# A change to a kernel

A Trainium2 kernel in raw Bass. Each change is traced through the code before it is run; then its result is given, and at the end why.

## The inputs

From the reference program:

~~~python
D_MODEL = 2048
BATCH = 1
SEQ = 256
DEPTH = 1
D_MIX = D_MODEL
D_RWKV = D_MIX // 2
RWKV_HEAD = 64
RWKV_HEADS = D_RWKV // RWKV_HEAD
D_POOL = D_MIX - D_RWKV
POOL_WINDOWS = (2, 4, 8, 16)
N_POOL_GROUPS = len(POOL_WINDOWS)
POOL_GROUP = D_POOL // N_POOL_GROUPS
DECAY_LORA = max(32, int(round(1.8 * D_RWKV ** 0.5 / 32)) * 32)
AAA_LORA = max(32, int(round(1.8 * D_RWKV ** 0.5 / 32)) * 32)
GATE_LORA = max(32, int(round(0.6 * D_RWKV ** 0.8 / 32)) * 32)
RWKV_SPLITS = (D_RWKV, 2 * D_RWKV, 3 * D_RWKV, 3 * D_RWKV + DECAY_LORA, 3 * D_RWKV + DECAY_LORA + AAA_LORA)
N_RWKV_COLS = 3 * D_RWKV + DECAY_LORA + AAA_LORA + GATE_LORA
D_IN = N_RWKV_COLS + D_POOL
D_FF = ((8 * D_MODEL // 3 + 255) // 256) * 256
CONV_WIDTH = 3
N_MOD = 6
RMS_EPS = 1e-6
GN_EPS = 64e-5
L2_EPS = 1e-12
D_CONV = D_MODEL // 2
N_HEADS = 16
N_KV_HEADS = 4
HEAD_DIM = 64
D_ATTN = N_HEADS * HEAD_DIM
D_KV = N_KV_HEADS * HEAD_DIM
WINDOW = 128
BLOCK = 128
ROPE_THETA = 10000.0
EPS = 1e-6
def setup_inputs(seed=0):
    out = dict(first_inputs(seed))
    for name, value in second_inputs(seed + 1).items():
        if name != "x":
            out[name + "_2"] = value
    return out
def setup_inputs(seed=0):
    import zlib
    import numpy as np
    out = dict(_drawn_inputs(seed))
    spreads = {}
    factors = {'a0': 3.887,
     'ln_x_w': 3.633,
     'ln_x_b': 8.0,
     'pool_b': 8.0,
     'conv_b': 7.147,
     'norm_mix_g_2': 2.962,
     'b_gate_2': 8.0,
     'sink_logits_2': 64.0,
     'norm_ffn_g_2': 14.03,
     'ffn_conv_b_2': 13.757,
     'norm_final_g_2': 7.875}
    for name, (base, spread) in spreads.items():
        noise = np.random.default_rng([zlib.crc32(name.encode()), seed]).standard_normal(out[name].shape)
        drawn = base * np.exp(spread * noise) if base else spread * noise
        out[name] = jnp.asarray(drawn.astype(out[name].dtype))
    for name, factor in factors.items():
        out[name] = (out[name] * factor).astype(out[name].dtype)
    return out
~~~

## The kernel

This version passes the check below. Parts that the changes do not touch are left out, as marked.

~~~python
from contextlib import ExitStack
import concourse.bass as bass
from concourse import mybir
ALU = mybir.AluOpType
ACT = mybir.ActivationFunctionType
AX = mybir.AxisListType
F32 = mybir.dt.float32
F32R = mybir.dt.float32r
P = 128
T = 256
DM = 2048
KT = DM // P
HEAD = 64
DR = DM // 2
NR = DR // P
DFF = 5632
NF = DFF // P
# ... lines 18 to 20 left out
CH = 64
CHUNK = 2048
HALF = CHUNK // 2
RING = 4
# ... lines 25 to 33 left out
ADA0 = 2 * KT
# ... lines 35 to 39 left out
FIRST_CHUNK = {}
_n = 0
for _name, _count in PHASES:
    FIRST_CHUNK[_name] = _n
    _n += _count
N_WEIGHT_CHUNKS = _n
def raw_order():
    w = FIRST_CHUNK["wkv"]
    order = [("w", c) for c in range(w + 2)]
# ... lines 49 to 58 left out
ORDER = [("first", r) for r in range(ADA0)] + raw_order()
N_RAW = len(ORDER)
PLACE = [r for r, (what, _) in enumerate(ORDER) if what == "w"]
ADA_PLACE = [r for r, (what, _) in enumerate(ORDER) if what == "ada"]
LAST_ADA = ADA_PLACE[-1]
RAW = [6 * KT + c for c in range(N_WEIGHT_CHUNKS)]
def source(r):
    what, n = ORDER[r]
    if what != "w":
        return n if what == "first" else ADA0 + n
    w = n - FIRST_CHUNK["wkv"]
    if 8 <= w < 8 * NGROUP:
        s, m = divmod(w - 8, 6)
        w = 8 * (s + 1) + m if s + 1 < NGROUP else 8 * (m // 2 + 1) + 6 + m % 2
    return RAW[FIRST_CHUNK["wkv"] + w]
TILES = {"lora": 3, "wkv": 32, "wout": 16, "up1": 88, "down1": 16, "qkv": 12, "cvb": 24, "gates": 32, "ao": 32,
         "mix": 16, "up2": 88, "down2": 16}
FIRST_TILE = {}
_n = 0
for _name, _ in PHASES:
    FIRST_TILE[_name] = _n
    _n += TILES[_name]
HALVES = {"lora": 2, "wkv": 2, "up1": 2, "qkv": 2, "cvb": 2, "gates": 2, "ao": 1, "up2": 2}
# ... lines 82 to 101 left out
def quarters(s, n, part):
    if s == SEGMENTS - 1:
        return [2 * n + part] if n < SEG_HALVES else []
    first = n + n // 2
# ... lines 106 to 114 left out
def tile_at(s, n):
    if s == 0:
        return n // 2 if n % 2 else None
    if s == SEGMENTS - 1:
        return n // 2 - 1 if n % 2 == 0 and 2 <= n <= 12 else None
# ... lines 120 to 126 stand in the diff
            return ctx.enter_context(nc.sbuf_tensor(name, shape, dt))
        def sem(name):
            return ctx.enter_context(nc.semaphore(name))
        raw = sb("raw", [P, RING, KT, P])
        whi = sb("whi", [P, RING, KT // 2, P], F32R)
        wlo = sb("wlo", [P, RING, KT // 2, P], F32R)
        act2 = sb("act2", [P, KT, 2, T], F32R)
# ... lines 134 to 138 left out
        gs = sb("gs", [P, 2, KT])
# ... lines 140 to 145 left out
        rstd = sb("rstd", [P, T])
        wssq = sb("wssq", [P, T])
        yb = sb("yb", [P, 4, T])
        ft = sb("ft", [P, 2, T])
        joined = sb("joined", [P, 2, T])
        small = sb("small", [P, 32])
        base = -(-nc.sbuf_base // 32) * 32
        end = nc.sbuf_usable_end
# ... lines 154 to 205 left out
        qkv = att("qkv", [P, 12, T])
# ... lines 207 to 228 left out
        bank = [ctx.enter_context(nc.psum_tensor(f"bank{n}", [P, 512], F32)) for n in range(8)]
        aux, ada = bank[2], bank[3]
        work = bank[4:8]
        raw_full = [sem(f"raw_full{n}") for n in range(RING)]
# ... lines 233 to 236 left out
        hi_ready, lo_ready, half_used, tile_sum = sem("hi_ready"), sem("lo_ready"), sem("half_used"), sem("tile_sum")
        token_shifted, tapped, opened, gate_ready = sem("token_shifted"), sem("tapped"), sem("opened"), sem("gate_ready")
# ... lines 239 to 245 left out
        dve_chain, pool_chain = sem("dve_chain"), sem("pool_chain")
# ... lines 247 to 256 left out
        mean_sum, centred, var_in, var_sum, gn_std, gn_out, mixed = (
            sem("mean_sum"), sem("centred"), sem("var_in"), sem("var_sum"), sem("gn_std"), sem("gn_out"), sem("mixed"))
        pool_z, pool_mm, pool_out = sem("pool_z"), sem("pool_mm"), sem("pool_out")
        rot_mm, roped, vt_mm, vt_ready = sem("rot_mm"), sem("roped"), sem("vt_mm"), sem("vt_ready")
        score_mm, masked, shifted, expd, divided = sem("score_mm"), sem("masked"), sem("shifted"), sem("expd"), sem("divided")
        av_mm, av_ready = sem("av_mm"), sem("av_ready")
        kk_half, kk_raw, normed_y, convolved = sem("kk_half"), sem("kk_raw"), sem("normed_y"), sem("convolved")
# ... lines 264 to 276 stand in the diff
        def small_half(t):
            return tile_bank(t)[:, T:2 * T]
        def pcol(name, n, count=1):
            return par[:, bass.ds(PCOL[name] + n, count)] if not isinstance(n, int) else par[:, PCOL[name] + n:PCOL[name] + n + count]
        def one(t, n):
            if isinstance(n, int):
                return t[:, n]
            return t[:, bass.ds(n, 1)].rearrange("p o n -> p (o n)")
        def col(t, n):
            return t[:, n:n + 1] if isinstance(n, int) else t[:, bass.ds(n, 1)]
# ... lines 287 to 294 left out
        def make_chain(eng, counter):
            now = {"n": 0, "i": 0, "per": 0, "due": 0}
            def link(ins):
                now["n"] += 1
                ins.then_inc(counter, 1)
                eng.wait_ge(counter, now["n"] + now["per"] * now["i"])
            def enter(i, start, per):
                now["due"] = now["n"] + per
                now["n"] -= per * start
                now["i"], now["per"] = i, per
            def leave(start, times):
                per = now["per"]
                now["n"] += per * start
                assert now["n"] == now["due"], f"{now['n'] - now['due']} links more in the loop's body than said"
                now["n"] += per * (times - 1)
                now["i"], now["per"] = 0, 0
            return link, enter, leave
        block = ctx.enter_context(nc.Block())
        @block.sync
        def _(sp):
            sp.dma_start(par[:], param_in).then_inc(par_loaded, 16)
# ... lines 316 to 334 stand in the diff
            for r in range(2, RING):
                load((r, 0, 0))
            with sp.Fori(1, ADA0 // RING) as i:
                for q in range(RING):
                    sp.wait_ge(ada_used, RING * i + (q - 3))
                    load((q, i, RING))
            def freed(r):
                what, n = ORDER[r]
                if what == "w":
# ... lines 344 to 365 stand in the diff
            sp.wait_ge(out_stored, 16 * 4)
        @block.tensor
        def _(pe):
            def product(k, i, dh, t, blocks, pair, starts, stops, ready=None):
                pe.wait_ge(lo_ready, k + 1 + dh * i)
                mm = blocks_product(k, t, blocks, pair, starts, stops, ready)
                mm.then_inc(half_used, 1)
            def blocks_product(k, t, blocks, pair, starts, stops, ready=None):
                for n, (b, kt) in enumerate(blocks):
                    if ready is not None:
                        pe.wait_ge(a_ready, ready + kt + 1)
                    wh, wl = whi[:, k % RING, b], wlo[:, k % RING, b]
                    last = n == len(blocks) - 1
                    nc.tensor.matmul(tile_bank(t), wh, flat(pair[:, kt]), start=starts and n == 0, stop=False)
                    mm = nc.tensor.matmul(small_half(t), wl, pair[:, kt, 0], start=False, stop=stops and last)
                return mm
# ... lines 382 to 396 stand in the diff
                    pe.wait_ge(lo_ready, k + 1)
                    for n in range(4 * (half // 2), 4 * (half // 2) + 4):
# ... lines 399 to 405 stand in the diff
                kt = n % KT
                pe.wait_ge(raw_full[r % RING], 16 * (r // RING + 1))
                if kt == 0 and n // KT:
                    pe.wait_ge(ada_copied, n // KT)
                src = raw[:, r % RING].rearrange("p k n -> p (k n)")
# ... lines 411 to 455 left out
            def lora_gate(j):
                pe.wait_ge(lora_out, 12 if j < 2 else 16)
                for p in range(2):
                    d = (2 * j + p) * P
                    dst = work[j % 4][:, p * T:(p + 1) * T]
# ... lines 461 to 467 left out
            def products_step(g):
                hold(prep_done, g + 1)
                for m in range(8):
                    q, p, hh = m // 4, m // 2 % 2, m % 2
                    rows = slice(64 * q, 64 * q + 64)
                    for e in range(2):
                        c = 2 * hh + e
                        for w in range(2):
                            dst = work[m // 2][64 * e:64 * e + 64, (m % 2) * 256 + w * 128:(m % 2) * 256 + w * 128 + 128]
# ... lines 477 to 481 left out
            def turn_step(g):
                pe.wait_ge(products_masked, 4 * g + 4)
                hold(token_shifted, LORA_CHUNKS + 6 + 6 * g)
                for n in range(12):
# ... lines 486 to 488 left out
                    src = vraw[:, p, cols] if w == 2 else bk[:, p, w, cols]
# ... lines 490 to 542 left out
            def u_step(g, c):
# ... lines 544 to 549 left out
                for m, p, q, ph in heads:
                    at = (2 * p + q) * CH
                    src = av[e:e + 64, 0, 2 * p + q] if c == 0 else rs[e:e + 64, 2 * p + q]
# ... lines 553 to 565 left out
            def y_step(g, c):
# ... lines 567 to 572 left out
                for p in range(2):
# ... lines 574 to 576 left out
                    for values in (None, us):
                        for m, _, q, ph in heads[2 * p:2 * p + 2]:
                            rows = slice(64 * q, 64 * q + 64)
                            dst = work[3][rows, p * T + c * CH:p * T + (c + 1) * CH]
# ... lines 581 to 606 left out
            def recurrence_step(n, g):
                first = {0: (products_step, ()), 1: (z_step, (0,)), 2: (t_step, (1,)), 3: (t_step, (2,)),
# ... lines 609 to 615 left out
                for part, steps in ((0, first), (1, then)):
                    if n in steps:
                        step, more = steps[n]
# ... lines 619 to 689 left out
            def loop(phase, body, times, fill, first=0):
                with pe.Fori(first, times) as i:
                    for n in range(2 * body):
                        full_half(phase, n, i, body, fill)
            def down(phase, which):
                def body(i):
                    for j in range(4):
                        t = FIRST_TILE[phase] + j
                        tile_wait(t, i, 4)
                        for c in range(3):
                            if j == 0:
                                pe.wait_ge(ff_ready, which * NF + min(DKT * c + DKT, NF))
                            k0 = 2 * (FIRST_CHUNK[phase] + 3 * j + c)
                            n = min(NF - DKT * c, DKT)
                            product(k0, i, 24, t, [(b, DKT * c + b) for b in range(8)], ff2, c == 0, False)
                            product(k0 + 1, i, 24, t, [(b - 8, DKT * c + b) for b in range(8, n)], ff2,
# ... lines 706 to 719 stand in the diff
            for p in range(2):
                mm = nc.tensor.matmul(work[0][:, p * T:(p + 1) * T], rot, qkv[:, 8 + p], start=True, stop=True)
            mm.then_inc(rot_mm, 1)
# ... lines 723 to 727 left out
            def attend(n, i, kv):
                j = 4 * kv + i
                if n == 0:
                    pe.wait_ge(roped, j + 2)
                    nc.tensor.matmul(work[0][:, 0:T], rot, one(qkv, 4 * kv + i), start=True, stop=True).then_inc(rot_mm, 1)
# ... lines 733 to 760 left out
            for kv in range(2):
                def body(i, kv=kv):
                    for n in range(8):
                        full_half("gates", 32 * kv + n, i, 4)
                        attend(n, i, kv)
# ... lines 766 to 771 left out
            with pe.Fori(0, 4) as i:
                for n in range(8):
                    k = 2 * FIRST_CHUNK["ao"] + n
                    t = FIRST_TILE["ao"] + n
                    tile_wait(t, i, 8)
                    pair = ya2 if n % 2 == 0 else oa2
# ... lines 778 to 784 stand in the diff
        @block.scalar
        def _(act):
            def cut_hi(k, i=0, dh=0, dr=0):
                if isinstance(i, int) and k + dh * i >= 2 * N_WEIGHT_CHUNKS:
                    return
                r = PLACE[k // 2] if k // 2 < N_WEIGHT_CHUNKS else N_RAW + k // 2 - N_WEIGHT_CHUNKS
                act.wait_ge(raw_full[r % RING], 16 * (r // RING + 1) + 16 * (dr // RING) * i)
                if k >= RING:
                    act.wait_ge(half_used, k - RING + 1 + dh * i)
                nc.scalar.activation(whi[:, k % RING], raw[:, r % RING, 8 * (k % 2):8 * (k % 2) + 8], ACT.Copy)\
                    .then_inc(hi_ready, 1)
            def lead(phase, n, i, body, dr=None):
                cut_hi(2 * FIRST_CHUNK[phase] + n + 3, i, 2 * body, body if dr is None else dr)
            def done(phase, n, i, body):
                act.wait_ge(half_used, 2 * FIRST_CHUNK[phase] + n + 1 + 2 * body * i)
# ... lines 800 to 810 stand in the diff
                            nc.scalar.activation(one(ahi, 4 * i + q), yb[:, q], ACT.Copy).then_inc(ahi_ready, 1)
# ... lines 812 to 817 stand in the diff
                    act.wait_ge(ssq_ready, 16 * s + ct + step * i)
                nc.scalar.activation(ft[:, ct % 2], source, ACT.Square).then_inc(sq_ready, 1)
            act.wait_ge(par_loaded, 16)
            nc.scalar.activation(crep[:], par[:, 0:KT].unsqueeze(2).to_broadcast([P, KT, 32]), ACT.Silu).then_inc(crep_ready, 1)
# ... lines 822 to 828 left out
            def copy_ada(n):
                act.wait_ge(ada_used, KT * (n + 1))
# ... lines 831 to 839 left out
            for n in range(2 * LORA_CHUNKS):
                lead("lora", n, 0, 0)
                if n % 2 == 1:
                    j = n // 2
                    act.wait_ge(tile_sum, j + 1)
                    nc.scalar.activation(lora_x[:, j], joined[:, j % 2], ACT.Identity, scale=om_mu[:, j:j + 1]).then_inc(scaled, 1)
# ... lines 846 to 850 left out
            def lora_decay(j):
                act.wait_ge(lora_mm, j + 1)
                for w, (dst, bias) in enumerate(((mix, "w0"), (aa, "a0"))):
                    for p in range(2):
                        nc.scalar.activation(dst[:, 2 * j + p], work[2 * (j % 2) + w][:, p * T:(p + 1) * T], ACT.Sigmoid,
                                             bias=pcol(bias, 2 * j + p)).then_inc(lora_out, 1)
            def shifted_tile(s, m):
# ... lines 858 to 861 left out
                dst = (kraw, rraw, vraw)[m // 2][:, m % 2]
# ... lines 863 to 919 left out
            def pool_outputs(j):
                act.wait_ge(pool_mm, j + 1)
                for d in range(2):
                    nc.scalar.activation(mix[:, NR + 2 * j + d], work[j % 3][:, d * T:(d + 1) * T], ACT.Identity,
                                         scale=pcol("pool_scale", 2 * j + d), bias=pbs[:, 2 * j + d:2 * j + d + 1])\
# ... lines 925 to 927 left out
            def segment(s):
                g, last = s - 1, s == SEGMENTS - 1
                for n in range(17):
# ... lines 931 to 955 left out
                    if s and n == 12:
                        variance_in(g)
                        if last:
                            act.wait_ge(half_used, READ_BEFORE["mixed"])
                            act.wait_ge(mixed, NGROUP - 1)
# ... lines 961 to 974 left out
            act.wait_ge(mixed, NGROUP)
# ... lines 976 to 987 left out
            def residual_square(phase, name, j, i):
                act.wait_ge(tile_sum, FIRST_TILE[phase] + j + 1 + 4 * i)
# ... lines 990 to 1001 left out
            def up(phase, conv, bias, tap, which):
                def tap_tile(j, i):
                    act.wait_ge(tile_sum, FIRST_TILE[phase] + j + 1 + 4 * i)
                    nc.scalar.activation(yb[:, j], joined[:, j % 2], ACT.Identity, scale=pcol(conv, 3 * j + tap + 12 * i),
                                         bias=pcol(bias, j + 4 * i)).then_inc(scaled, 1)
                def silu(p, i):
                    act.wait_ge(tapped, 2 * which * NF + 2 * p + 2 + 4 * i)
                    nc.scalar.activation(yb[:, 2 * p + 1], yb[:, 2 * p + 1], ACT.Silu).then_inc(silu_ready, 1)
# ... lines 1010 to 1032 stand in the diff
                high(1, 21)
            def down(phase, name):
                def body(i):
                    for j in range(4):
                        for n in range(6 * j, 6 * j + 6):
                            lead(phase, n, i, 12)
                        residual_square(phase, name, j, i)
                with act.Fori(0, 3) as i:
                    body(i)
# ... lines 1042 to 1056 stand in the diff
                    lead("cvb", n, i, 12)
                    if n % 6 == 5:
                        act.wait_ge(opened, n // 6 + 1 + 4 * i)
                        nc.scalar.activation(one(yahi, n // 6 + 4 * i), ft[:, (n // 6) % 2], ACT.Copy).then_inc(yahi_ready, 1)
# ... lines 1061 to 1082 left out
            for kv in range(2):
                def body(i, kv=kv):
                    for n in range(8):
                        cut_hi(2 * FIRST_CHUNK["gates"] + 32 * kv + n + 3, i, 8, 4)
                        if n % 2 == 1:
                            j = 16 * kv + n // 2
                            act.wait_ge(tile_sum, FIRST_TILE["gates"] + j + 1 + 4 * i)
                            nc.scalar.activation(one(gates, j + 4 * i), one(gates, j + 4 * i), ACT.Sigmoid,
                                                 bias=pcol("b_gate", j + 4 * i)).then_inc(gate_ready, 1)
                        attend(n, i, kv)
# ... lines 1093 to 1096 left out
            act.wait_ge(half_used, READ_BEFORE["gmix"])
            with act.Fori(0, 4) as i:
                for n in range(8):
                    lead("ao", n, i, 4)
                    if n % 2 == 1:
                        act.wait_ge(merged, n // 2 + 1 + 4 * i)
# ... lines 1103 to 1109 stand in the diff
            for q in range(1, 4, 2):
                act.wait_ge(xnew, KT + q + 1)
                act.dma_start(out[:, 4 * q:4 * q + 4], x[:, 4 * q:4 * q + 4]).then_inc(out_stored, 16)
        @block.vector
        def _(dve):
            link, enter, leave = make_chain(dve, dve_chain)
            def cut_lo(k, i=0, dh=0, dr=0):
                if isinstance(i, int) and k + dh * i >= 2 * N_WEIGHT_CHUNKS:
                    return
                r = PLACE[k // 2] if k // 2 < N_WEIGHT_CHUNKS else N_RAW + k // 2 - N_WEIGHT_CHUNKS
                dve.wait_ge(hi_ready, k + 1 + dh * i)
                nc.vector.tensor_tensor(wlo[:, k % RING], raw[:, r % RING, 8 * (k % 2):8 * (k % 2) + 8],
                                        whi[:, k % RING].bitcast(F32), ALU.subtract).then_inc(lo_ready, 1)
            def lead(phase, n, i, body, dr=None):
# ... lines 1124 to 1137 stand in the diff
                    if not (isinstance(i, int) and i == 0):
                        dve.wait_ge(a_ready, 16 * f + q + 1 + 4 * i - 4)
                    nc.vector.scalar_tensor_tensor(out=yb[:, q], in0=one(x, q + 4 * i), scalar=scale(q + 4 * i), in1=rstd[:],
                                                   op0=ALU.mult, op1=ALU.mult).then_inc(normed, 1)
                def low_tile(q, i):
                    dve.wait_ge(normed, 16 * u + q + 1 + 4 * i)
                    dve.wait_ge(ahi_ready, 16 * f + q + 1 + 4 * i)
                    nc.vector.scalar_tensor_tensor(out=one(alo, q + 4 * i), in0=yb[:, q],
                                                   scalar=0.0 if shift is None else col(mod[:, shift], q + 4 * i),
                                                   in1=one(ahi, q + 4 * i).bitcast(F32), op0=ALU.add, op1=ALU.subtract)\
                        .then_inc(a_ready, 1)
                def four(i):
                    normed_tile(0, i)
                    normed_tile(1, i)
                    for q in range(4):
                        if q < 2:
# ... lines 1154 to 1161 stand in the diff
            nc.vector.tensor_tensor(pbs[:], pcol("pool_b", 0, NR), pcol("pool_scale", 0, NR), ALU.mult).then_inc(derived, 1)
            dve.wait_ge(derived, 3)
            def mod_columns(n):
                dve.wait_ge(ada_turned, n + 1)
                src = aux[:, :].rearrange("p (b g r) -> p g b r", b=4, g=4)[:, :, :, 0]
                dst = mod[:, n].rearrange("p (g b) -> p g b", g=4)
                bias = pcol("b_ada", KT * n, KT).rearrange("p (g b) -> p g b", g=4)
                nc.vector.tensor_tensor(dst, src, bias, ALU.add).then_inc(mod_ready, 1)
            def norm_scale(n, which, name):
                dve.wait_ge(mod_ready, which + 1)
# ... lines 1172 to 1189 left out
            def preparation(n, i):
# ... lines 1191 to 1199 left out
                if n == 4 + 2 * late:
                    dve.wait_ge(token_shifted, LORA_CHUNKS + 2 + 6 * i)
                    nc.vector.tensor_scalar(kk[:, 0], kraw[:, 0], pcol("k_k", 2 * i), None, ALU.mult).then_inc(kk_half, 1)
                    dve.wait_ge(kk_half, i + 1)
                    nc.vector.tensor_scalar(kk[:, 1], kraw[:, 1], pcol("k_k", 2 * i + 1), None, ALU.mult).then_inc(kk_raw, 1)
# ... lines 1205 to 1341 left out
            def joined_tile(s, m):
                t = FIRST_TILE["wkv"] + wkv_tile(s, m)
                pooled = m - 6 if s == 0 else m + 2
                kept_whole = s == SEGMENTS - 1 or m >= 6
                dve.wait_ge(half_used, 2 * FIRST_CHUNK["wkv"] + 2 * wkv_tile(s, m) + 2)
                halves = tile_bank(t).rearrange("p (h t) -> p t h", h=2)
                nc.vector.tensor_reduce(mix[:, NR + pooled] if kept_whole else joined[:, t % 2], halves, AX.X, ALU.add)\
                    .then_inc(tile_sum, 1)
# ... lines 1350 to 1355 left out
            def segment(s):
                last = s == SEGMENTS - 1
                for n in range(17):
# ... lines 1359 to 1382 left out
                    elif n == 13:
                        dve.wait_ge(mixed, NGROUP - 1)
                        mixed_low(0, 4, 0)
            def mixed_low(first, count, at):
                dve.wait_ge(ahi_ready, 16 * FILLS.index("mixed") + at + count)
                nc.vector.tensor_tensor(alo[:, first:first + count], mix[:, first:first + count],
                                        ahi[:, first:first + count].bitcast(F32), ALU.subtract).then_inc(a_ready, count)
# ... lines 1390 to 1396 left out
            dve.wait_ge(mixed, NGROUP)
            mixed_low(6, 2, 14)
            def residual_tile(phase, j, i, scale):
                t = FIRST_TILE[phase] + j
                dst = one(x, j + 4 * i)
# ... lines 1402 to 1423 left out
            def up(phase, conv, taps, which):
                def gate(p, i):
                    dve.wait_ge(silu_ready, which * NF + p + 1 + 2 * i)
                    nc.vector.tensor_tensor(ft[:, p], yb[:, 2 * p + 1], yb[:, 2 * p], ALU.mult).then_inc(gated, 1)
                def low(p, i):
                    dve.wait_ge(ffhi_ready, which * NF + p + 1 + 2 * i)
                    nc.vector.tensor_tensor(one(fflo, p + 2 * i), ft[:, p], one(ffhi, p + 2 * i).bitcast(F32),
                                            ALU.subtract).then_inc(ff_ready, 1)
                def taps_of(j, i):
                    dve.wait_ge(scaled, SCALED[phase] + j + 1 + 4 * i)
                    for m, (tap, back) in enumerate(taps):
                        dst, src = (slice(back, T), slice(0, T - back)) if back > 0 else (slice(0, T + back), slice(-back, T))
                        ins = nc.vector.scalar_tensor_tensor(out=yb[:, j, dst], in0=joined[:, j % 2, src],
                                                             scalar=pcol(conv, 3 * j + tap + 12 * i), in1=yb[:, j, dst],
                                                             op0=ALU.mult, op1=ALU.add)
# ... lines 1439 to 1466 stand in the diff
            def down(phase, scale):
                def body(i):
                    for j in range(4):
                        for n in range(6 * j, 6 * j + 6):
                            lead(phase, n, i, 12)
                        done(phase, 6 * j + 5, i, 12)
                        residual_tile(phase, j, i, scale)
                with dve.Fori(0, 3) as i:
                    enter(i, 0, 4)
                    body(i)
                    leave(0, 3)
                body(3)
            def scaled_x(name, kt):
                nc.vector.scalar_tensor_tensor(out=x[:, kt], in0=x[:, kt], scalar=pcol(name, kt), in1=rstd[:],
# ... lines 1481 to 1487 stand in the diff
            link(nc.vector.tensor_tensor(gs[:, 0], pcol("norm_f_g", 0, KT), pcol("norm_mix_g", 0, KT), ALU.mult))
            dve.wait_ge(derived, 5)
            dve.sem_inc(constants, 1)
# ... lines 1491 to 1504 stand in the diff
                    lead("cvb", n, i, 12)
                    j = n // 6
                    t = FIRST_TILE["cvb"] + n // 2
                    if n % 2 == 1:
                        join(yb[:, 0] if n % 6 == 1 else yb[:, 3], "cvb", n // 2, i, 12)
# ... lines 1510 to 1525 left out
            def rope(dst, src, turned_bank):
                link(nc.vector.tensor_tensor(turned_rot, turned_bank, sin, ALU.mult))
                link(nc.vector.tensor_tensor(dst, src, cos, ALU.mult))
                nc.vector.tensor_tensor(dst, dst, turned_rot, ALU.add).then_inc(roped, 1)
# ... lines 1530 to 1572 left out
            for kv in range(2):
                def body(i, kv=kv):
                    for n in range(8):
                        cut_lo(2 * FIRST_CHUNK["gates"] + 32 * kv + n + 2, i, 8, 4)
                        if n % 2 == 1:
                            j = 16 * kv + n // 2
                            join(one(gates, j + 4 * i), "gates", j, i, 4)
                        attend(n, i, kv)
# ... lines 1581 to 1586 left out
            dve.wait_ge(gate_ready, 2 * KT)
            with dve.Fori(0, 4) as i:
# ... lines 1589 to 1599 left out
                        nc.vector.tensor_tensor(ft[:, part], yb[:, 2 * part], yb[:, 2 * part + 1], ALU.add).then_inc(merged, 1)
                        dve.wait_ge(ahi_ready, 16 * FILLS.index("gmix") + n // 2 + 1 + 4 * i)
                        nc.vector.tensor_tensor(one(alo, ct), ft[:, part], one(ahi, ct).bitcast(F32), ALU.subtract).then_inc(a_ready, 1)
# ... lines 1603 to 1609 stand in the diff
            dve.wait_ge(weighed, KT)
            for q in range(4):
                nc.vector.tensor_tensor(x[:, 4 * q:4 * q + 4], x[:, 4 * q:4 * q + 4],
                                        rstd[:].unsqueeze(1).to_broadcast([P, 4, T]), ALU.mult).then_inc(xnew, 1)
        @block.gpsimd
        def _(pool):
            link, enter, leave = make_chain(pool, pool_chain)
# ... lines 1617 to 1651 left out
            for j in range(NPOOL):
                last_tile = wkv_tile(0, 7) if j == 0 else wkv_tile(SEGMENTS - 1, 2 * j - 1)
                pool.wait_ge(tile_sum, FIRST_TILE["wkv"] + last_tile + 1)
                u = mix[:, NR + 2 * j:NR + 2 * j + 2]
                link(nc.gpsimd.tensor_copy(pad_a[:, :, 16:16 + T], u))
                src, dst = pad_a, pad_b
                for level in range(j + 1):
                    step = 1 << level
                    link(nc.gpsimd.tensor_tensor(dst[:, :, 16:16 + T], src[:, :, 16:16 + T], src[:, :, 16 - step:16 + T - step], ALU.add))
                    src, dst = dst, src
                link(nc.gpsimd.tensor_tensor(dst[:, :, 16:16 + T], src[:, :, 16:16 + T],
                                             pool_inv[:, j].unsqueeze(1).to_broadcast([P, 2, T]), ALU.mult))
                nc.gpsimd.tensor_tensor(u, dst[:, :, 16:16 + T], u, ALU.subtract).then_inc(pool_z, 1)
# ... lines 1665 to 1689 left out
def _constants():
# ... lines 1691 to 1700 left out
    half = HEAD // 2
# ... lines 1702 to 1712 left out
def kernel(**inputs):
# ... lines 1714 to 1719 left out
    low = 3 * DR
# ... lines 1721 to 1725 left out
    order = [h for j in range(NR) for h in ((j, j + 4) if j < 4 else (j + 4, j + 8))]
# ... lines 1727 to 1732 left out
    up1, up2 = _chunks(a["w_up"][0]), _chunks(a["ffn_w_up_2"][0])
    wa = _chunks(np.concatenate([a["w_out_a_2"][0], a["w_o_attn_2"][0][cols]], 0))
    stream = np.empty((N_RAW, 128, CHUNK), f)
# ... lines 1736 to 1770 left out
        "norm_ffn_g": _columns(a["norm_ffn_g_2"]), "conv2_w": taps(a["ffn_conv_w_2"][0], True),
# ... lines 1772 to 1791 left out
~~~

## The check

Each version is built for the chip and then run in the instruction-level simulator with its race detector on. The run must end, and the outputs must be finite and agree with the reference within bounds. A version can fail by a data race, a semaphore race, a deadlock, NaN or inf, wrong values, a read of memory that it has not written, or a refusal by the build. The simulator fills memory that was never written with NaN and refuses most reads of bytes that still belong to an earlier tile.

## Change 1, to the kernel above

~~~diff
--- before.py
+++ after.py
@@ -120,7 +120,7 @@
     return {2: 0, 5: 1, 8: 2, 10: 3, 13: 4, 16: 5}.get(n)
 def wkv_tile(s, m):
     return m if s == 0 else OPEN_HALVES // 2 + (s - 1) * SEG_HALVES // 2 + m
-WOUT_ORDER = (0, 1, 2, 3, 8, 9, 10, 11, 12, 13, 14, 15, 4, 5, 6, 7)
+FOUR_ORDER = {"wout": (0, 1, 2, 3, 8, 9, 10, 11, 12, 13, 14, 15, 4, 5, 6, 7), "up1": range(KT), "qkv": range(KT), "up2": range(KT)}
 def blocks_program(nc, stream, x_in, param_in, lora_in, pool_w_in, pool_inv_in, res_in, wkv_in, att_in, out):
     with ExitStack() as ctx:
         def sb(name, shape, dt=F32):
@@ -264,13 +264,15 @@
         yahi_ready, ya_ready, merged = sem("yahi_ready"), sem("ya_ready"), sem("merged")
         pt_mm, pt_ready, o_mm, oahi_ready, oa_ready = sem("pt_mm"), sem("pt_ready"), sem("o_mm"), sem("oahi_ready"), sem("oa_ready")
         def tile_bank(t):
+            if isinstance(t, tuple):
+                return bank[((0, 1, 3, 7) if t[0] == "wout" else (4, 5, 6, 7))[t[1]]][:, :]
             for phase in ("up1", "up2"):
                 n = t - FIRST_TILE[phase]
                 if 0 <= n < TILES[phase]:
                     return bank[(0, 1, 4, 5)[n % 4]][:, :]
             n = t - FIRST_TILE["wout"]
             if 0 <= n < TILES["wout"]:
-                return bank[(0, 1, 3, 7)[n] if n < 4 else (4, 5, 0, 1)[n % 4]][:, :]
+                return bank[(0, 1, 3, 7)[n % 4]][:, :]
             return bank[t % 2][:, :]
         def large_half(t):
             return tile_bank(t)[:, 0:T]
@@ -316,19 +318,20 @@
             sp.dma_start(res[:], res_in).then_inc(res_loaded, 16)
             def load(r):
                 static, i, per = r
-                four = static - PLACE[FIRST_CHUNK["wout"]]
-                if 0 <= four < 4:
-                    first, kt = RAW[FIRST_CHUNK["wout"]], WOUT_ORDER[4 * four]
-                    src = stream[first:first + 4, :, kt * P:(kt + 4) * P].rearrange("j p n -> p j n")
-                    dst = raw[:, static % RING].rearrange("p (j k) n -> p j (k n)", j=4)
-                    sp.dma_start(dst, src).then_inc(raw_full[static % RING], 16)
-                    return
                 dst = raw[:, static % RING].rearrange("p k n -> p (k n)")
                 if isinstance(i, int):
                     src = stream[source(static + per * i)]
                 else:
                     src = stream[bass.ds(per * i + source(static), 1)].rearrange("o p n -> p (o n)")
                 sp.dma_start(dst, src).then_inc(raw_full[static % RING], 16)
+            def load_four(phase):
+                for n in range(4):
+                    r = PLACE[FIRST_CHUNK[phase]] + n
+                    freed(r - RING)
+                    first, kt = source(r - n), FOUR_ORDER[phase][4 * n]
+                    src = stream[first:first + 4, :, kt * P:(kt + 4) * P].rearrange("j p n -> p j n")
+                    dst = raw[:, r % RING].rearrange("p (j k) n -> p j (k n)", j=4)
+                    sp.dma_start(dst, src).then_inc(raw_full[r % RING], 16)
             for r in range(2):
                 load((r, 0, 0))
             sp.dma_start(x[:], x_in).then_inc(x_loaded, 16)
@@ -344,22 +347,23 @@
                     sp.wait_ge(lo_ready, 2 * n + 2)
                 else:
                     sp.wait_ge(ada_used, (0 if what == "first" else ADA0) + n + 1)
-            looped = max(LAST_ADA + RING, PLACE[FIRST_CHUNK["wout"] + 3]) + 1
-            for r in range(ADA0, looped):
+            assert PLACE[FIRST_CHUNK["wout"]] >= LAST_ADA + RING
+            for r in range(ADA0, PLACE[FIRST_CHUNK["wout"]]):
                 freed(r - RING)
                 load((r, 0, 0))
                 if r == ADA0 + RING - 1:
                     sp.dma_start(lora_w[:], lora_in).then_inc(lora_loaded, 16)
                     sp.dma_start(cw[:], wkv_in).then_inc(wkv_loaded, 16)
-            c0 = ORDER[looped - RING][1]
-            count = (N_RAW - looped) // RING
-            with sp.Fori(0, count) as i:
-                for q in range(RING):
-                    sp.wait_ge(lo_ready, 2 * (c0 + q) + 2 + 2 * RING * i)
-                    load((looped + q, i, RING))
-            for q in range((N_RAW - looped) % RING):
-                sp.wait_ge(lo_ready, 2 * (c0 + q) + 2 + 2 * RING * count)
-                load((looped + q + RING * count, 0, 0))
+            ends = [PLACE[FIRST_CHUNK[phase]] for phase in FOUR_ORDER][1:] + [N_RAW]
+            for phase, end in zip(FOUR_ORDER, ends):
+                load_four(phase)
+                looped = PLACE[FIRST_CHUNK[phase]] + 4
+                c0 = ORDER[looped - RING][1]
+                assert (end - looped) % RING == 0
+                with sp.Fori(0, (end - looped) // RING) as i:
+                    for q in range(RING):
+                        sp.wait_ge(lo_ready, 2 * (c0 + q) + 2 + 2 * RING * i)
+                        load((looped + q, i, RING))
             for q in range(0, 4, 2):
                 sp.wait_ge(xnew, KT + q + 1)
                 sp.dma_start(out[:, 4 * q:4 * q + 4], x[:, 4 * q:4 * q + 4]).then_inc(out_stored, 16)
@@ -382,15 +386,16 @@
             def tile_wait(t, i, dt, banks=2):
                 if t >= 2:
                     pe.wait_ge(tile_sum, t + 1 - banks + dt * i)
-            def full_half(phase, n, i, per_iter, fill=None):
+            def full_half(phase, n, i, per_iter, fill=None, free=False):
                 k = 2 * FIRST_CHUNK[phase] + n
                 t = FIRST_TILE[phase] + n // 2
-                if n % 2 == 0:
+                if n % 2 == 0 and not free:
                     tile_wait(t, i, per_iter, 4 if phase in ("wout", "up1", "up2") else 2)
                 ready = 16 * FILLS.index(fill) if fill is not None and n < 2 else None
                 product(k, i, 2 * per_iter, t, [(b, 8 * (n % 2) + b) for b in range(8)], act2,
                         n % 2 == 0, n % 2 == 1, ready)
-            def first_four(phase, order, fill):
+            def first_four(phase, fill):
+                order = FOUR_ORDER[phase]
                 f = FILLS.index(fill)
                 for half in range(8):
                     k = 2 * FIRST_CHUNK[phase] + half
@@ -399,7 +404,7 @@
                         if half % 2 == 0:
                             pe.wait_ge(a_ready, 16 * f + n + 1)
                         for j in range(2):
-                            mm = blocks_product(k, FIRST_TILE[phase] + 2 * (half % 2) + j, [(4 * j + n % 4, order[n])], act2,
+                            mm = blocks_product(k, (phase, 2 * (half % 2) + j), [(4 * j + n % 4, order[n])], act2,
                                                 n == 0, n == KT - 1)
                     mm.then_inc(half_used, 1)
             def ada_chunk(r, n):
@@ -706,14 +711,18 @@
                                     False, c == 2)
                 with pe.Fori(0, 4) as i:
                     body(i)
-            first_four("wout", WOUT_ORDER, "mixed")
+            first_four("wout", "mixed")
             loop("wout", 4, 4, None, 1)
             stat("x1")
-            loop("up1", 4, 22, "h2")
+            first_four("up1", "h2")
+            for n in range(8):
+                full_half("up1", n, 1, 4, free=n < 4)
+            loop("up1", 4, 22, None, 2)
             down("down1", 0)
             stat("x2")
-            for n in range(24):
-                full_half("qkv", n, 0, 0, "u1")
+            first_four("qkv", "u1")
+            for n in range(8, 24):
+                full_half("qkv", n, 0, 0, free=n < 12)
             loop("cvb", 12, 2, None)
             pe.wait_ge(att_loaded, 16)
             pe.wait_ge(tile_sum, FIRST_TILE["cvb"])
@@ -778,7 +787,10 @@
                     product(k, i, 8, t, [(b, b) for b in range(8)], pair, True, True)
             loop("mix", 4, 4, "gmix")
             stat("x4")
-            loop("up2", 4, 22, "u2")
+            first_four("up2", "u2")
+            for n in range(8):
+                full_half("up2", n, 1, 4, free=n < 4)
+            loop("up2", 4, 22, None, 2)
             down("down2", 1)
             stat("x5")
         SCALED = {"lora": 0, "wkv": 3, "up1": 3 + 6 * NGROUP, "up2": 3 + 6 * NGROUP + 2 * NF}
@@ -800,11 +812,11 @@
             def std(name):
                 act.wait_ge(stat_ready, SUMS.index(name) + 1)
                 nc.scalar.activation(rstd[:], aux[:, 0:T], ACT.Sqrt, bias=rms_eps, scale=1.0 / DM).then_inc(std_ready, 1)
-            def fill_hi(fill, shift):
+            def fill_hi(fill, shift, phase=None):
                 f = FILLS.index(fill)
                 if READ_BEFORE[fill]:
                     act.wait_ge(half_used, READ_BEFORE[fill])
-                with act.Fori(0, 4) as i:
+                def four(i):
                     for q in range(4):
                         act.wait_ge(normed, 16 * (f if f == 0 else f - 1 if f < 4 else f - 2) + q + 1 + 4 * i)
                         if shift is None:
@@ -812,6 +824,14 @@
                         else:
                             nc.scalar.activation(one(ahi, 4 * i + q), yb[:, q], ACT.Identity, bias=col(mod[:, shift], 4 * i + q))\
                                 .then_inc(ahi_ready, 1)
+                if phase is None:
+                    with act.Fori(0, 4) as i:
+                        four(i)
+                else:
+                    for i in range(4):
+                        four(i)
+                        for n in (i,) if i < 3 else range(3, 8):
+                            lead(phase, n, 0, 0)
             def square(name, ct, i, step, source):
                 s = SUMS.index(name)
                 if not isinstance(i, int) or ct + step * i >= 2:
@@ -1010,23 +1030,31 @@
                 def high(p, i):
                     act.wait_ge(gated, which * NF + p + 1 + 2 * i)
                     nc.scalar.activation(one(ffhi, p + 2 * i), ft[:, p], ACT.Copy).then_inc(ffhi_ready, 1)
-                def body(i, first=False):
+                def body(i):
                     for n in range(8):
                         if n % 2 == 0 and n:
                             tap_tile(n // 2 - 1, i)
-                        if n == 0 and not first:
+                        if n == 0:
                             tap_tile(3, i - 1)
                         lead(phase, n, i, 4)
                         if n == 5:
                             silu(0, i)
-                        if n == 1 and not first:
+                        if n == 1:
                             silu(1, i - 1)
                         if n == 6:
                             high(0, i)
-                        if n == 2 and not first:
+                        if n == 2:
                             high(1, i - 1)
-                body(0, True)
-                with act.Fori(1, 22) as i:
+                def second():
+                    after = {0: ((tap_tile, 0, 0), (tap_tile, 1, 0)), 1: ((silu, 0, 0), (tap_tile, 2, 0), (tap_tile, 3, 0)),
+                             2: ((high, 0, 0),), 3: ((tap_tile, 0, 1), (silu, 1, 0)), 4: ((tap_tile, 1, 1), (high, 1, 0)),
+                             5: ((silu, 0, 1),), 6: ((tap_tile, 2, 1), (high, 0, 1))}
+                    for n in range(8):
+                        lead(phase, n, 1, 4)
+                        for step, j, i in after.get(n, ()):
+                            step(j, i)
+                second()
+                with act.Fori(2, 22) as i:
                     body(i)
                 tap_tile(3, 21)
                 silu(1, 21)
@@ -1042,15 +1070,15 @@
                 body(3)
             residual("wout", "x1", True)
             std("x1")
-            fill_hi("h2", 3)
+            fill_hi("h2", 3, "up1")
             up("up1", "conv_w", "conv_b", 2, 0)
             down("down1", "x2")
             act.dma_start(catt[:], att_in).then_inc(att_loaded, 16)
             act.wait_ge(twice_ready, 1)
             nc.scalar.activation(wssq[:], ada[:, 0:T], ACT.Sqrt, bias=eps_twice, scale=1.0 / DM).then_inc(twice_std, 1)
             std("x2")
-            fill_hi("u1", None)
-            for n in range(24):
+            fill_hi("u1", None, "qkv")
+            for n in range(8, 24):
                 lead("qkv", n, 0, 0)
             with act.Fori(0, 2) as i:
                 for n in range(24):
@@ -1103,7 +1131,7 @@
                         nc.scalar.activation(one(ahi, n // 2 + 4 * i), ft[:, (n // 2) % 2], ACT.Copy).then_inc(ahi_ready, 1)
             residual("mix", "x4")
             std("x4")
-            fill_hi("u2", None)
+            fill_hi("u2", None, "up2")
             up("up2", "conv2_w", "conv2_b", 1, 1)
             down("down2", "x5")
             std("x5")
@@ -1124,14 +1152,17 @@
                 cut_lo(2 * FIRST_CHUNK[phase] + n + 2, i, 2 * body, body if dr is None else dr)
             def done(phase, n, i, body):
                 dve.wait_ge(half_used, 2 * FIRST_CHUNK[phase] + n + 1 + 2 * body * i)
-            def join(dst, phase, j, i=0, per=0):
-                dve.wait_ge(half_used, 2 * FIRST_CHUNK[phase] + (j + 1) * HALVES[phase] + HALVES[phase] * per * i)
-                halves = tile_bank(FIRST_TILE[phase] + j).rearrange("p (h t) -> p t h", h=2)
+            def join(dst, phase, j, i=0, per=0, four=False):
+                if four:
+                    dve.wait_ge(half_used, 2 * FIRST_CHUNK[phase] + 8)
+                else:
+                    dve.wait_ge(half_used, 2 * FIRST_CHUNK[phase] + (j + 1) * HALVES[phase] + HALVES[phase] * per * i)
+                halves = tile_bank((phase, j) if four else FIRST_TILE[phase] + j).rearrange("p (h t) -> p t h", h=2)
                 nc.vector.tensor_reduce(dst, halves, AX.X, ALU.add).then_inc(tile_sum, 1)
             def reciprocal_std(name):
                 dve.wait_ge(std_ready, SUMS.index(name) + 1)
                 link(nc.vector.reciprocal(rstd[:], rstd[:]))
-            def fill_lo(fill, scale, shift, rstd=rstd):
+            def fill_lo(fill, scale, shift, rstd=rstd, phase=None):
                 f = FILLS.index(fill)
                 u = f if f == 0 else f - 1 if f < 4 else f - 2
                 def normed_tile(q, i):
@@ -1154,8 +1185,15 @@
                             normed_tile(q + 2, i)
                         low_tile(q, i)
                 four(0)
-                with dve.Fori(1, 4) as i:
-                    four(i)
+                if phase is None:
+                    with dve.Fori(1, 4) as i:
+                        four(i)
+                else:
+                    lead(phase, 0, 0, 0)
+                    for i in range(1, 4):
+                        four(i)
+                        for n in {1: (1,), 2: (2, 3), 3: (4, 5, 6, 7)}[i]:
+                            lead(phase, n, 0, 0)
             dve.wait_ge(par_loaded, 16)
             nc.vector.tensor_scalar(om_mu[:], pcol("mu", 0, 27), -1.0, 1.0, ALU.mult, ALU.add).then_inc(derived, 1)
             nc.vector.tensor_scalar(om_ka[:], pcol("k_a", 0, NR), -1.0, 1.0, ALU.mult, ALU.add).then_inc(derived, 1)
@@ -1439,28 +1477,43 @@
                         if m == 0:
                             link(ins)
                     ins.then_inc(tapped, 1)
-                def body(i, first=False):
+                def body(i):
                     for n in range(8):
                         lead(phase, n, i, 4)
                         if n % 2 == 1:
                             join(joined[:, n // 2 % 2], phase, n // 2, i, 4)
                         elif n:
                             taps_of(n // 2 - 1, i)
-                        elif not first:
+                        else:
                             taps_of(3, i - 1)
                         if n == 6:
                             gate(0, i)
-                        if n == 2 and not first:
+                        if n == 2:
                             gate(1, i - 1)
                         if n == 7:
                             low(0, i)
-                        if n == 3 and not first:
+                        if n == 3:
                             low(1, i - 1)
-                body(0, True)
-                with dve.Fori(1, 22) as i:
-                    enter(i, 1, 4)
+                def joined_tile(j, i):
+                    if j + 4 * i >= 2:
+                        dve.wait_ge(tapped, 2 * which * NF + j + 4 * i - 1)
+                    join(joined[:, j % 2], phase, j, i, 4, four=i == 0)
+                def second():
+                    after = {0: ((joined_tile, 0, 0), (joined_tile, 1, 0)),
+                             1: ((taps_of, 0, 0), (taps_of, 1, 0), (joined_tile, 2, 0), (joined_tile, 3, 0)),
+                             2: ((gate, 0, 0), (taps_of, 2, 0), (joined_tile, 0, 1)),
+                             3: ((taps_of, 3, 0), (low, 0, 0), (joined_tile, 1, 1)),
+                             4: ((gate, 1, 0), (taps_of, 0, 1)), 5: ((low, 1, 0), (taps_of, 1, 1), (joined_tile, 2, 1)),
+                             6: ((taps_of, 2, 1), (gate, 0, 1)), 7: ((joined_tile, 3, 1), (low, 0, 1))}
+                    for n in range(8):
+                        lead(phase, n, 1, 4)
+                        for step, j, i in after[n]:
+                            step(j, i)
+                second()
+                with dve.Fori(2, 22) as i:
+                    enter(i, 2, 4)
                     body(i)
-                    leave(1, 21)
+                    leave(2, 20)
                 taps_of(3, 21)
                 gate(1, 21)
                 low(1, 21)
@@ -1481,7 +1534,7 @@
                                                op0=ALU.mult, op1=ALU.mult).then_inc(xnew, 1)
             residual("wout", 2, True)
             reciprocal_std("x1")
-            fill_lo("h2", lambda n: col(gs[:, 1], n), 3)
+            fill_lo("h2", lambda n: col(gs[:, 1], n), 3, phase="up1")
             up("up1", "conv_w", ((1, 1), (0, 2)), 0)
             nc.vector.memset(eps_sum, RMS_EPS).then_inc(derived, 1)
             nc.vector.memset(eps_twice, RMS_EPS * RMS_EPS).then_inc(derived, 1)
@@ -1491,14 +1544,16 @@
             down("down1", 5)
             dve.wait_ge(twice_std, 1)
             link(nc.vector.reciprocal(wssq[:], wssq[:]))
-            fill_lo("u1", lambda n: col(gs[:, 0], n), None, wssq)
+            fill_lo("u1", lambda n: col(gs[:, 0], n), None, wssq, "qkv")
             reciprocal_std("x2")
-            for n in range(24):
+            for n in range(8, 24):
                 lead("qkv", n, 0, 0)
-                if n < KT:
-                    scaled_x("norm_f_g", n)
+                if n < 10:
+                    for j in (2 * n - 16, 2 * n - 15):
+                        join(qkv[:, j], "qkv", j, four=True)
                 if n % 2 == 1:
                     join(qkv[:, n // 2], "qkv", n // 2)
+                scaled_x("norm_f_g", n - 8)
             with dve.Fori(0, 2) as i:
                 enter(i, 0, 12)
                 for n in range(24):
@@ -1603,7 +1658,7 @@
                 leave(0, 4)
             residual("mix", None)
             reciprocal_std("x4")
-            fill_lo("u2", lambda n: pcol("norm_ffn_g", n), None)
+            fill_lo("u2", lambda n: pcol("norm_ffn_g", n), None, phase="up2")
             up("up2", "conv2_w", ((0, 1), (2, -1)), 1)
             down("down2", None)
             reciprocal_std("x5")
~~~

### Trace

1. Hunks in order.
- `WOUT_ORDER` becomes `FOUR_ORDER`, with entries for wout, up1, qkv, up2.
- `tile_bank` takes tuples: wout on banks 0,1,3,7, the others on 4,5,6,7. Integer wout tiles use `(0, 1, 3, 7)[n % 4]`.
- SP: `load_four` serves four phases, each followed by its own `Fori`. It touches `raw`, `raw_full`, `lo_ready`.
- PE: `full_half` gains `free`; `first_four` is used for h2, u1, u2; the loops start at 2, and qkv at half 8. It touches `a_ready`, `half_used`, `tile_sum`.
- ACT: `fill_hi` is unrolled with leads; `up` gets `second()`; the qkv leads start at 8.
- DVE: `join(four=True)`, `fill_lo` with leads, `second()` with `tapped` waits, `enter(i, 2, 4)`/`leave(2, 20)`, and moved qkv joins and `scaled_x`.

2. Does the integer wout bank change alter anything? The wout loop calls `full_half` with t = FIRST_TILE + n//2, so n//2 is 0..3 even for i = 1..3. `residual_tile` likewise uses static j 0..3. Both resolved to (0,1,3,7) before, and the table's other half was never indexed. Producer and reader still agree.

3. SP counts. Chunks after each first four: wout 16-4 = 12. up1 with down1: 88-4 plus 48 (three chunks per tile) = 132. qkv 12-4, cvb 24, gates 32, ao 16 and mix 16 give 96. up2 with down2: 132. All are multiples of 4, so the second assert holds. The first, `PLACE[FIRST_CHUNK["wout"]] >= LAST_ADA + RING`, depends on `raw_order` lines that are left out; the printed text neither breaks nor proves it.

4. Is the quarter load placed correctly? Load n carries kt 4n..4n+3 (for wout, four kt from its own `FOUR_ORDER` entry) of four tiles, laid out as `(j k)`. The even half holds j = 0,1 and the odd half j = 2,3. `first_four` reads block `4 * j + n % 4` into tile `2 * (half % 2) + j`: outside wout, half 3 (chunk 1, odd) reads kt 4..7 for tiles 2 and 3, which matches. up1 and qkv have one chunk per tile (two halves of 8 blocks), so `kt * P` selects the right columns. `source(r - n)` is `RAW` of the phase's first chunk.

5. Is each raw slot free? `freed(r - RING)` waits `lo_ready` 2c+2 for the chunk four earlier. That subtract follows `hi_ready`, so both readers are done. In the loop c0 is the phase's first chunk F, and F+4+q waits on chunk F+q. The slot ring continues without a gap across the phases.

6. Can the unrolled fill deadlock? Write h for 2F. Before the fill the previous phase has cut hi through h+2 and lo through h+1.
- DVE `four(0)` and ACT `four(0)` pair up. ACT lead 0 cuts h+3, needing `half_used` h, which holds. DVE lead 0 cuts lo h+2, whose hi already exists.
- ACT lead 1 needs h+1: PE half 0 needs `a_ready` 4 and `lo_ready` h+1, both met by then.
- DVE leads 2 and 3 follow its `four(2)`. Lead 3 needs hi h+5 from ACT lead 2, which follows ACT `four(2)` and needs half 1 used. Half 1 needs lo h+1, present.
- After `four(3)`, ACT lead 3 needs half 2 used: `a_ready` 8 and lo index h+2, present. ACT lead 7 needs half 6 used: `a_ready` 16 and lo index h+6 from DVE lead 4, whose hi comes from ACT lead 3.
- DVE lead 7 (lo h+9) takes hi from ACT lead 6. Every dependency points backwards.

7. Are `yb`, `whi` and `wlo` safe there? `normed_tile` for i ≥ 1 waits `a_ready` 16f+q+1+4i-4, the low tile that last read `yb[:, q]`; that tile itself waited `ahi_ready`, so ACT's read is over too. `cut_hi` waits `half_used` k-3, and `cut_lo` inherits that through `hi_ready`.

8. PSUM. For up1, banks 4..6 were last used by the pool steps and bank 7 by wout; all were read before x1, and PE reaches the first product only after `a_ready`. Tiles 4 and 5 then use banks 0,1 with `free`: their last wout readers precede the fill on DVE, so `a_ready` covers them. Tile 6 goes to bank 4 and waits FT+2+1-4+4 = FT+3, past tile 0's join. Tile 7, bank 5, waits FT+4. Tile 8, bank 0, waits FT+5, past tile 4. A middle tile keeps distance four.

9. qkv: tiles 4 and 5 go to banks t%2, free since down1 was summed. Tile 6 (half 12) waits `tile_sum` t-1, which is five qkv joins, past tile 4. Joins run 0,1 at n=8, then 2,3 and 4 at n=9, then 5 at n=11: twelve in order. `scaled_x` receives 0..15 once each, after the fill read x. The rotation that reuses bank 4 waits `tile_sum` FIRST_TILE["cvb"], after the four joins. For up2, attention readers of banks 4..7 are ordered through ACT's `ahi_ready` and DVE's `a_ready`.

10. `second()`, first trips.
- DVE n=0 joins tiles 0,1 after h+8. ACT n=0 taps them after lead(0,1), which needs h+8; half 7 needs lo index h+7 from DVE fill lead 5.
- DVE n=1 runs taps 0,1, then joins 2,3 waiting `tapped` 1 and 2. ACT n=1 runs silu 0, then tap tiles 2,3.
- DVE n=2 gate 0 follows silu; it joins tile 4 at `tapped` 3 and `half_used` h+10, with lo h+9 already cut.
- ACT n=2 high 0 waits `gated`; ACT n=3 then overwrites `yb[:, 0]`, which gate 0 has finished reading. DVE n=3 low 0 uses that high and joins tile 5 at `tapped` 4, h+12, with lo h+11 cut at n=1.

11. `second()`, later trips. ACT n=4 tap tile 5 needs `tile_sum` FT+6 from DVE n=3; high 1 needs gate 1 at DVE n=4, whose silu came at ACT n=3. DVE n=5 low 1 and join of tile 6 need `tapped` 5, h+14 and lo h+13 from n=3. ACT n=6 overwrites `yb[:, 2]` after high 1 saw gate 1. DVE n=6 gate 0 of i=1 needs silu from ACT n=5. DVE n=7 joins tile 7 at `tapped` 6 and h+16, lo h+15 from n=5, and low uses high from ACT n=6. Body(2) then begins with tap tile 3 of i=1, as its n==0 branch expects.

12. Chain count: seven taps link before the loop (tiles 0..6), then four per trip. `enter(i, 2, 4)` subtracts 8, so trip 2 waits old+1. Trips 2..21 number 20, matching `leave(2, 20)`. The last trip leaves the taps of tile (3, 21) to the tail.

13. Operands: unrolled integer indices go through `one` and `col`, which accept integers. `range(KT)` is indexable. `fill_lo("u1", ..., None, wssq, "qkv")` binds rstd and phase properly. Each bank's accumulation opens with a 512-column start matmul at n==0. The Trainium skill's PSUM page says such a start clears bits only in its own bank, so four groups open in four banks do not disturb each other.

14. Weighing: no wait was found unmet and no overwrite unordered. The riskiest new access is tile 6 writing bank 4 while tile 0 may still be read; `tile_wait` at FT+3 closes it. For `joined`, `dve.wait_ge(tapped, ...)` closes it. What remains is the unseen `raw_order` behind one assert. The forecast is a pass.

Verdict before the run: it passes the check (chance of passing: 88 in 100).

### Result

The version passed the check.

## Why change 1 passed

A near version failed with a data race:

~~~text
RaceCondition: Single-core race (core 0)
WRITE(joined) without proper synchronization with prior op READ(joined) which is DVE instruction #566, but this WRITE is only synchronized with DVE instructions through #565.
[cut]
~~~

From that version to this one:

~~~diff
--- before.py
+++ after.py
@@ -1496,4 +1496,6 @@
                             low(1, i - 1)
                 def joined_tile(j, i):
+                    if j + 4 * i >= 2:
+                        dve.wait_ge(tapped, 2 * which * NF + j + 4 * i - 1)
                     join(joined[:, j % 2], phase, j, i, 4, four=i == 0)
                 def second():
~~~

The tightest place is the two-slot `joined` buffer in `second()`. `taps_of` issues two operations that read `joined[:, j % 2, src]`. The first is linked and waited for; the second only does `ins.then_inc(tapped, 1)`. In `body`, each join comes after the next tile's taps, whose linked wait covers the older read.

`second()` breaks that spacing three times. At n=1, tile 3 is joined right after taps 0 and 1 and join 2, so the last reader of its slot is tap 1's unlinked second operation. At n=2, tile 4 follows taps 2; at n=3, tile 5 follows taps 3 and `low`.

`dve.wait_ge(tapped, 2 * which * NF + j + 4 * i - 1)` closes all three: tile J waits for J-1 tapped tiles, hence for tile J-2, its slot's last reader.

The near version lacks exactly this wait and its `if`. Its message has a write of `joined` ordered through #565 but not after read #566. Likely these are the two operations of tap 1 in up1, and the write is join 3; the message does not name the tile.

The deciding rule, that a DVE write needs a wait even after an earlier DVE read, comes from the message. The Trainium skill's Vector page warns only of same-engine read-after-write. The chip's behaviour was not run.

The trace in hindsight. The forecast was right. Step 10 decided it, with `tapped` 1, 2, 3 and 4 for tiles 2 to 5; step 11 gives 5 and 6 for tiles 6 and 7, and step 14 names the wait. The trace did not single out tiles 3, 4 and 5 as the joins that no linked wait covers. The counts 12, 132, 96 and 132, the seven links and the 20 trips recount correctly. Step 3 left an assert on the unseen `raw_order`, which the pass settles. Steps 8 and 9 rest partly on left-out recurrence, pool and attention lines for the earlier readers of banks 4 to 7; the pass settles those for the simulator.

To carry over. When a loop body over a two-slot buffer is reordered, find for each write the last read of its slot and the wait that covers that very instruction, even on the same Vector queue; a linked wait on the first of two reads leaves the second uncovered.
